# A change to a kernel

A Trainium2 kernel in raw Bass. Each change is traced through the code before it is run; then its result is given, and at the end why.

## The inputs

From the reference program:

~~~python
D_MODEL = 1024
BATCH = 1
SEQ = 512
DEPTH = 1
N_META = 16
ATT_HEADS = 8
ATT_HEAD_DIM = D_MODEL // 16
ATT_WIDTH = ATT_HEADS * ATT_HEAD_DIM
KV_LATENT = D_MODEL // 8
IDX_HEADS = 4
IDX_DIM = D_MODEL // 16
TOPK_MAX = 256
Q_BLOCK = 128
ML_HEADS = 4
ML_V_DIM = D_MODEL // 8
ML_QK_DIM = ML_V_DIM // 2
ML_WIDTH = ML_HEADS * ML_V_DIM
ML_CHUNK = 64
CONV_WIDTH = 4
GATE_SOFTCAP = 15.0
M_INIT = -1e30
D_FF = ((8 * D_MODEL // 3 + 255) // 256) * 256
LN_EPS = 1e-5
IN_SIZES = (ATT_WIDTH, KV_LATENT, IDX_HEADS * IDX_DIM, IDX_DIM, IDX_HEADS,
            2 * ML_HEADS * ML_QK_DIM, ML_WIDTH, ML_WIDTH, ML_HEADS, ML_HEADS)
D_IN = sum(IN_SIZES)
kernel_name = "hymba_dsa_mlstm_macaron_deepnorm"
_drawn_inputs = setup_inputs
def setup_inputs(seed: int = 0) -> dict:
    key = jax.random.key(seed)
    ks = jax.random.split(key, 24)
    beta = (8 * DEPTH) ** -0.25
    f32 = jnp.float32
    def nrm(k, shape, scale):
        return jax.random.normal(k, shape, f32) * scale
    return {
        "x": nrm(ks[0], (BATCH, SEQ, D_MODEL), 1.0),
        "meta_tokens": nrm(ks[1], (N_META, D_MODEL), 1.0),
        "ln1_g": 1.0 + nrm(ks[2], (DEPTH, D_MODEL), 0.02),
        "ln1_b": nrm(ks[3], (DEPTH, D_MODEL), 0.02),
        "ffn1_w_gate": nrm(ks[4], (DEPTH, D_MODEL, D_FF), D_MODEL ** -0.5),
        "ffn1_w_up": nrm(ks[5], (DEPTH, D_MODEL, D_FF), D_MODEL ** -0.5),
        "ffn1_w_down": nrm(ks[6], (DEPTH, D_FF, D_MODEL), D_FF ** -0.5 * beta),
        "w_in": nrm(ks[7], (DEPTH, D_MODEL, D_IN), D_MODEL ** -0.5),
        "w_uk": nrm(ks[8], (DEPTH, ATT_HEADS, ATT_HEAD_DIM, KV_LATENT), ATT_HEAD_DIM ** -0.5),
        "w_uv": nrm(ks[9], (DEPTH, ATT_HEADS, KV_LATENT, ATT_HEAD_DIM), KV_LATENT ** -0.5),
        "kv_norm_g": 1.0 + nrm(ks[10], (DEPTH, KV_LATENT), 0.02),
        "conv_w": nrm(ks[11], (DEPTH, CONV_WIDTH, 2 * ML_HEADS * ML_QK_DIM), CONV_WIDTH ** -0.5),
        "b_igate": nrm(ks[12], (DEPTH, ML_HEADS), 0.1),
        "b_fgate": jnp.linspace(3.0, 6.0, ML_HEADS, dtype=f32)[None, :] + nrm(ks[13], (DEPTH, ML_HEADS), 0.1),
        "ml_norm_g": 1.0 + nrm(ks[14], (DEPTH, ML_WIDTH), 0.02),
        "w_out": nrm(ks[15], (DEPTH, D_MODEL, D_MODEL), D_MODEL ** -0.5 * beta),
        "ln2_g": 1.0 + nrm(ks[16], (DEPTH, D_MODEL), 0.02),
        "ln2_b": nrm(ks[17], (DEPTH, D_MODEL), 0.02),
        "ffn2_w_gate": nrm(ks[18], (DEPTH, D_MODEL, D_FF), D_MODEL ** -0.5),
        "ffn2_w_up": nrm(ks[19], (DEPTH, D_MODEL, D_FF), D_MODEL ** -0.5),
        "ffn2_w_down": nrm(ks[20], (DEPTH, D_FF, D_MODEL), D_FF ** -0.5 * beta),
        "ln3_g": 1.0 + nrm(ks[21], (DEPTH, D_MODEL), 0.02),
        "ln3_b": nrm(ks[22], (DEPTH, D_MODEL), 0.02),
    }
def setup_inputs(seed=0):
    import zlib
    import numpy as np
    out = dict(_drawn_inputs(seed))
    spreads = {}
    factors = {'kv_norm_g': 8.0,
     'b_igate': 64.0,
     'ml_norm_g': 44.838,
     'ln2_g': 2.832,
     'ln2_b': 2.835,
     'ln3_g': 7.568,
     'ln3_b': 7.78}
    for name, (base, spread) in spreads.items():
        noise = np.random.default_rng([zlib.crc32(name.encode()), seed]).standard_normal(out[name].shape)
        drawn = base * np.exp(spread * noise) if base else spread * noise
        out[name] = __import__('jax').numpy.asarray(drawn.astype(out[name].dtype))
    for name, factor in factors.items():
        out[name] = (out[name] * factor).astype(out[name].dtype)
    return out
~~~

## The kernel

This version passes the check below. Parts that the changes do not touch are left out, as marked.

~~~python
from contextlib import ExitStack
import numpy as np
import concourse.bass as bass
from concourse import mybir
F32 = mybir.dt.float32
F32R = mybir.dt.float32r
ALU = mybir.AluOpType
ACT = mybir.ActivationFunctionType
AX = mybir.AxisListType
P = 128
D = 1024
KT = D // P
N_META = 16
SEQ = 512
T = N_META + SEQ
# ... lines 16 to 29 left out
START = [0] + [N_META + P * j for j in range(4)]
ROWS = [N_META] + [P] * 4
NT = len(START)
END = [s + r for s, r in zip(START, ROWS)]
# ... lines 34 to 62 left out
DROPS = END[1] - TOPK
def build(nc, a, out):
    ctx = ExitStack()
    with ctx:
        def sb(name, shape, dt=F32, scope=ctx):
            return scope.enter_context(nc.sbuf_tensor(name, shape, dt))
        def sem(name):
            return ctx.enter_context(nc.semaphore(name))
        ps = ctx.enter_context(nc.psum_tensor("ps", [P, 8, 512], F32))
# ... lines 72 to 84 left out
        def cols(v, p):
            return halves(v) if p == 0 else v[:, N_META:T]
        def flat(v, p):
            return v if p == 0 else v[:, N_META:T]
        def bank(b, p):
            return pair(b) if p == 0 else ps[:, b, :]
        def moving(v, p):
            if p == 0:
                return [(e, HT, v[:, e * HT:(e + 1) * HT]) for e in range(2)]
            return [(0, SEQ, v[:, N_META:T])]
        def halves(v):
            return v.rearrange("p (b n) -> p b n", b=2)
        def part(v, p, e):
            return v[:, e * HT:(e + 1) * HT] if p == 0 else v[:, N_META + e * HALF_SEQ:N_META + (e + 1) * HALF_SEQ]
        def part_bank(b, p, e):
            return ps[:, b + e, 0:(HT, HALF_SEQ)[p]]
        def parts(v, p):
            return halves(v) if p == 0 else halves(v[:, N_META:T])
# ... lines 103 to 106 left out
        xl = sb("xl", [P, KT, T], F32R, split_scope)
        with ExitStack() as s:
            xin = sb("xin", [P, NT, D], F32, s)
        with ExitStack() as s:
            hh = sb("hh", [P, FT, T], F32R, s)
            hl = sb("hl", [P, FT, T], F32R, s)
        with ExitStack() as s:
            qi = sb("qi", [P, 4, T], F32, s)
            qa = sb("qa", [P, 4, T], F32, s)
            ql = sb("ql", [P, ATT_H, T], F32, s)
            ct = sb("ct", [P, T], F32, s)
            cs = sb("cs", [P, NT, 256], F32, s)
            wuk = sb("wuk", [P, 4, LAT], F32, s)
            wuv = sb("wuv", [P, ATT_H, ATT_D], F32, s)
            qk = sb("qk", [P, 4, T], F32, s)
            upad = sb("upad", [P, 4 * (T + CONV - 1)], F32, s)
            v1 = sb("v1", [P, NT, ML_H, VW], F32, s)
            sg = sb("sg", [P, 4, T], F32, s)
            sc = sb("sc", [P, sum(END[1:])], F32, s)
            rows = sb("rows", [P, 2, T], F32, s)
            kvg = sb("kvg", [P, LAT], F32, s)
            bg = sb("bg", [P, 8], F32, s)
# ... lines 129 to 134 stand in the diff
            crms = sb("crms", [P, 2, NT], F32, s)
            smax = sb("smax", [P, NT, ATT_H], F32, s)
            nmax = sb("nmax", [P, NT, ATT_H], F32, s)
            rsum = sb("rsum", [P, NT, ATT_H], F32, s)
            rinv = sb("rinv", [P, NT, ATT_H], F32, s)
            bst = sb("bst", [P, ML_H * 4, 6], F32, s)
            mv = sb("mv", [P, ML_H * 4, 2], F32, s)
            mls = sb("mls", [P, 3, ML_H * 4], F32, s)
        split_scope.close()
        with ExitStack() as s:
            zrow = sb("zrow", [P, 4, D], F32, s)
            gb = sb("gb", [P, 2, D], F32, s)
        bst3 = sil[:, 0, 0:4 * KT * 6].rearrange("p (j n) -> p j n", j=4)
        mv3 = sil[:, 0, 192:200].rearrange("p (j n) -> p j n", j=4)
        sd3, rstd3 = sil[:, 0, 200:204], sil[:, 0, 204:208]
        SC_OFF = [None] + [sum(END[1:j]) for j in range(1, NT)]
        kit = qi[:, 2, :]
        wt_flat = ql[:, :, :].rearrange("p h t -> p (h t)")
        TP0 = [0]
        for G in range(GROUPS):
            TP0.append(TP0[-1] + G // 2 + 2)
        sel = wt_flat[:, 0:4 * P]
        selp = wt_flat[:, 4 * P:6 * P]
        esp = wt_flat[:, 6 * P:6 * P + 2 * SEQ].rearrange("p (c q) -> p c q", c=2)
        qs = wt_flat[:, 6 * P + 2 * SEQ:6 * P + 4 * SEQ].rearrange("p (c q) -> p c q", c=2)
        st = wt_flat[:, 6 * P + 4 * SEQ:6 * P + 4 * SEQ + 8 * VW].rearrange("p (j c v) -> p j c v", j=4, c=2)
# ... lines 161 to 164 left out
        e_arg, k_arg = sil[0:4, 0, :], sil[0:4, 1, :]
# ... lines 166 to 173 left out
        ig_row, lf_row = ht[0:4, 0, :], ht[0:4, 1, :]
        def yml(h):
            return (ht if h < 2 else rows)[:, h % 2, N_META:T]
        def turned_head(h):
            return ps[:, 5 + 2 * (h % 2), :]
        b_row, m_row = rows[0:4, 0, :], rows[0:4, 1, :]
# ... lines 180 to 207 left out
        par_in = sem("par_in")
        pad_ready = sem("pad_ready")
        idx_done = sem("idx_done")
        relu_done = sem("relu_done")
        acc_done = sem("acc_done")
        idx_masked = sem("idx_masked")
        keep_ready = sem("keep_ready")
        bias_ready = sem("bias_ready")
        mask_ready = sem("mask_ready")
        dv = sem("dv")
        ac = sem("ac")
        pl = sem("pl")
        c_ms = sem("c_ms")
        c_sd = sem("c_sd")
        c_ready = sem("c_ready")
        ct_turned = sem("ct_turned")
        ct_ready = sem("ct_ready")
        ki_turned = sem("ki_turned")
        ki_ready = sem("ki_ready")
        gate_in = sem("gate_in")
        gate_act = sem("gate_act")
# ... lines 229 to 234 stand in the diff
        qk_ready = sem("qk_ready")
        nm_spread = sem("nm_spread")
        esp_spread = sem("esp_spread")
        esp_ready = sem("esp_ready")
        qs_ready = sem("qs_ready")
        kt_turned = sem("kt_turned")
        kw_ready = sem("kw_ready")
        inc_done = sem("inc_done")
        st_ready = sem("st_ready")
        wt_ready = sem("wt_ready")
        arg_done = sem("arg_done")
        exp_done = sem("exp_done")
        s_turned = sem("s_turned")
        wt_masked = sem("wt_masked")
        num_done = sem("num_done")
        num_copied = sem("num_copied")
        ml_var = sem("ml_var")
        ml_sd = sem("ml_sd")
        hn_ready = sem("hn_ready")
        hn_turned = sem("hn_turned")
        yml_ready = sem("yml_ready")
# ... lines 256 to 314 left out
        def _(sp):
            w_in = kview(a["w_in"])
            w_out = kview(a["w_out"])
            def load_inputs(c):
                w = slice(c * (D // 2), (c + 1) * (D // 2))
                sp.dma_start(xin[0:N_META, 0, w], a["meta_tokens"][:, w]).then_inc(rows_in[c], 16)
# ... lines 321 to 324 left out
            def load_gate_up(p, s, f, u, first=False):
# ... lines 326 to 328 left out
                if first and s == 0:
                    load_inputs(0)
                    for m, w in enumerate((g, v)):
                        sp.dma_start(dst[:, m, 0:4], w[:, 0:4, bass.ts(f, P)]).then_inc(first_in[m], 16)
                    load_inputs(1)
                    for m, w in enumerate((g, v)):
# ... lines 335 to 410 left out
        def _(pool):
            n_pl = [0]
            def link(ins):
                n_pl[0] += 1
                ins.then_inc(pl, 1)
                pool.wait_ge(pl, n_pl[0])
            def constants():
                link(pool.memset(ident[:, :], 0.0))
                pool.affine_select(out=ident[:, :], in_=ident[:, :], compare_op=ALU.not_equal, fill=1.0,
                                   base=0, pattern=[[-1, P]], channel_multiplier=1).then_inc(const_ready, 1)
                pool.memset(mean_w[:, :], 1.0 / D).then_inc(const_ready, 1)
            def x_lo(k, hi_sem, n, done, p):
                pool.wait_ge(hi_sem, n)
                pool.tensor_tensor(flat(xl[:, k, :], p), flat(x[:, k, :], p), flat(xh[:, k, :], p).bitcast(F32), ALU.subtract)\
                    .then_inc(done, 1)
            def sums(p):
# ... lines 427 to 437 left out
                def add(m, sq_slot, n):
                    pool.wait_ge(s["z_done"], n)
                    pool.tensor_tensor(zs, zs, flat(x[:, m, :], p), ALU.add).then_inc(s["zsum_done"], 1)
                    pool.wait_ge(s["sq_done"], n)
                    pool.tensor_tensor(ss, ss, flat(sil[:, sq_slot, :], p), ALU.add).then_inc(s["sums_done"], 1)
                    pool.wait_ge(s["zsum_done"], n)
                    pool.wait_ge(s["sums_done"], n + 2)
                if p != 1:
                    with pool.Fori(0, KT // 2 - 1) as i:
                        for e in range(2):
                            add(2 * i + e, e, 2 * i + (e + 1))
                    add(KT - 2, 0, KT - 1)
                    return
                for m in range(KT - 1):
                    add(m, m % 2, m + 1)
            def norm_lo(p):
                for k in range(KT - OWN_LO):
                    x_lo(k, F[p]["aff_done"], k + 1, F[p]["split_done"], p)
            def mix_lo(n):
                u = MIX0 + n
                pool.wait_ge(w_hi, u + 1)
                pool.tensor_tensor(wlo[:, u % 2, :], wraw[:, u % 2, :], whi[:, u % 2, :].bitcast(F32), ALU.subtract)\
                    .then_inc(w_lo, 1)
            def mixer():
                pool.wait_ge(w_lo, MIX0)
                mix_lo(0)
# ... lines 464 to 477 stand in the diff
                                   base=DROPS - P, pattern=[[-8, 2], [-1, 8]], channel_multiplier=1)\
                    .then_inc(keep_ready, 1)
                norm_lo(0)
                pool.wait_ge(w_lo, MIX0 + 2)
                mix_lo(2)
                for j in range(1, NT):
                    pool.wait_ge(acc_done, 4 * j)
                    d = sc[:, SC_OFF[j] + START[j]:SC_OFF[j] + END[j]]
                    pool.affine_select(out=d, in_=d, compare_op=ALU.is_ge, fill=-MASKED if j == 1 else MASKED, base=0,
                                       pattern=[[-1, P]], channel_multiplier=1).then_inc(idx_masked, 1)
                def causal_mask(j):
                    pool.wait_ge(bias_ready, j)
                    d = sc[:, SC_OFF[j] + START[j]:SC_OFF[j] + END[j]]
                    pool.affine_select(out=d, in_=d, compare_op=ALU.is_ge, fill=UNPICKED, base=0,
                                       pattern=[[-1, P]], channel_multiplier=1).then_inc(mask_ready, 1)
                def decay_mask(h):
                    pool.wait_ge(exp_done, h + 1)
# ... lines 495 to 500 stand in the diff
                mix_lo(7)
                decay_mask(0)
                decay_mask(1)
                causal_mask(2)
                mix_lo(8)
                decay_mask(2)
                decay_mask(3)
                mix_lo(9)
                causal_mask(3)
                mix_lo(N_PROJ)
                causal_mask(NT - 1)
                for h in range(ML_H):
                    pool.wait_ge(yml_hi, h + 1)
                    pool.tensor_tensor(xl[:, 4 + h, N_META:T], yml(h), xh[:, 4 + h, N_META:T].bitcast(F32),
                                       ALU.subtract)\
                        .then_inc(yml_lo, 1)
                mix_lo(N_PROJ + 1)
            constants()
            for k in range(KT):
                if k not in X_OWN:
                    x_lo(k, xin_hi, k + 1, x_split, 0)
# ... lines 522 to 525 left out
            for n, q in enumerate(SHARED_ROWS):
                pool.wait_ge(scaled, n + 1)
                v = half_row(zrow, q)
                pool.tensor_tensor(v, v, gb[:, 1, (q % 2) * 512:(q % 2 + 1) * 512], ALU.add).then_inc(out_pool, 1)
        @block.scalar
        def _(act):
            n_ac = [0]
            def link(ins):
                n_ac[0] += 1
                ins.then_inc(ac, 1)
                act.wait_ge(ac, n_ac[0])
            def hi(u, s, width, late, first=False):
# ... lines 538 to 540 left out
                act.activation(whi[:, s, 0:width], wraw[:, s, 0:width], ACT.Copy).then_inc(w_hi, 1)
            def input_hi():
                for k in range(KT):
                    if k in (0, 2):
                        act.wait_ge(first_in[k // 2], 16)
                        act.activation(first_part(whi, k // 2), first_part(wraw, k // 2), ACT.Copy).then_inc(first_hi, 1)
                    if k == KT // 2:
                        act.wait_ge(raw_in[0], 32)
                        act.activation(second_parts(whi), second_parts(wraw), ACT.Copy).then_inc(w_hi, 1)
# ... lines 550 to 552 left out
                    act.activation(xh[:, k, :], x[:, k, :], ACT.Copy).then_inc(xin_hi, 1)
            def ffn(p):
                s, u0, late = F[p], UNIT0[p], p > 0
                def hidden(f, e, first):
# ... lines 557 to 561 left out
                    act.activation(flat(hh[:, f, :], p), flat(ht[:, e, :], p), ACT.Copy).then_inc(s["hh_done"], 1)
# ... lines 563 to 589 left out
            def last_rows(t):
                act.wait_ge(z_turned, KT + t)
                act.activation(zrow[:, 2 * t:2 * t + 2, D - P:D], ps[:, 5 + t, 0:HALF_SEQ].rearrange("p (j c) -> p j c", j=2),
                               ACT.Copy).then_inc(z_copied, 1)
                act.wait_ge(var3_done, t + 1)
                act.activation(sd3[:, 2 * t:2 * t + 2], mv3[:, 2 * t:2 * t + 2, 1], ACT.Sqrt).then_inc(sd3_done, 1)
            def copy_rows(m, e):
                act.wait_ge(z_turned, m + 1)
                act.activation(zrow[:, :, bass.ts(m, P)], ps[:, 4 + e, :].rearrange("p (j c) -> p j c", j=4), ACT.Copy)\
# ... lines 599 to 632 left out
            def proj_out(n, src, dst, func=ACT.Copy):
                filled(act, n)
                act.activation(dst, src, func).then_inc(proj_evac, 1)
            def mixer():
                for c in range(2):
                    proj_out(c, ps[:, 2 * c, :], qi[:, c, N_META:T])
                hi(MIX0 + 2, 0, UW, False)
                for n, (j0, j1) in ((2, (0, 4)), (3, (4, 5))):
# ... lines 641 to 643 left out
                    act.activation(halves(dst) if n == 2 else dst, src, ACT.Copy).then_inc(proj_evac, 1)
                hi(MIX0 + 3, 1, UW, True)
                act.wait_ge(c_ms, 1)
                act.activation(crms[:, 1, :], crms[:, 0, :], ACT.Sqrt).then_inc(c_sd, 1)
                for c in range(2):
                    act.wait_ge(ki_turned, c + 1)
                    r = slice(64 * c, 64 * c + 64)
                    act.activation(kit[r, 0:END[3]], ps[r, 4 + 2 * c, 0:END[3]], ACT.Copy)
                    act.activation(kit[r, END[3]:T], ps[r, 5 + 2 * c, 0:P], ACT.Copy).then_inc(ki_ready, 1)
                proj_out(4, ps[:, 0, :], qa[:, 0, N_META:T])
                for k in range(4 * (NT - 1)):
                    j = 1 + k // 4
                    act.wait_ge(idx_done, k + 1)
                    if k >= 2:
                        act.wait_ge(acc_done, k - 1)
                    src = keys(ROWS[j], END[j], 4 + 2 * (k % 2))
                    dst = like_keys(sil[0:ROWS[j], k % 2, 0:END[j]], END[j])
                    act.activation(dst, src, ACT.Relu).then_inc(relu_done, 1)
                act.wait_ge(gate_in, 1)
                link(act.activation(gate[:, :, :], gate[:, :, :], ACT.Tanh, scale=1.0 / SOFTCAP))
                link(act.activation(gate2[:, :, :], gate[:, :, 4:8], ACT.Exp, scale=-SOFTCAP))
                act.activation(gate2[:, :, :], gate2[:, :, :], ACT.Ln, bias=1.0).then_inc(gate_act, 1)
                proj_out(5, ps[:, 2, :], qa[:, 1, N_META:T])
                act.wait_ge(ct_turned, 1)
# ... lines 668 to 676 stand in the diff
                        proj_out(2 * n + c, pair(2 * c), halves(up[:, 2 * (n - 4) + c, CONV - 1:CONV - 1 + T]))
                    hi(MIX0 + n + 2, n % 2, UW, True)
                def v_out(n, part):
                    h0 = 2 * (n - 6)
                    if part == 0:
                        proj_out(2 * n, ps[:, 0:2, :].rearrange("p b (j h v) -> p (b j) h v", j=2, h=2),
                                 v1[:, 0:4, h0:h0 + 2, 0:ML_DV])
                    else:
                        proj_out(2 * n + 1, ps[:, 2, 0:256].rearrange("p (h v) -> p h v", h=2),
                                 v1[:, 4, h0:h0 + 2, 0:ML_DV])
                        hi(MIX0 + n + 2, n % 2, UW, True)
                def o_out(use):
                    proj_out(use, ps[:, 2 * (use % 2), :], sg[:, use - 16, N_META:T], ACT.Sigmoid)
                def silu_qk(c):
                    act.wait_ge(conv_done, c + 1)
                    act.activation(qk[:, c, :], qk[:, c, :], ACT.Silu).then_inc(qk_ready, 1)
                def decays(h):
                    act.wait_ge(nm_spread, h + 1)
                    for j in range(1, NT):
                        act.activation(wts[:, j - 1, place[h], :], ps[:, 5 + h % 2, (j - 1) * P:j * P], ACT.Relu,
                                       bias=tok[:, j, h:h + 1], scale=-1.0).then_inc(arg_done, 1)
                    act.wait_ge(arg_done, 4 * (h + 1))
                    act.activation(wts[:, :, place[h], :], wts[:, :, place[h], :], ACT.Exp, scale=-1.0).then_inc(exp_done, 1)
                def copy_num(j):
                    for c, b in ((0, 4), (1, 7)):
                        act.wait_ge(num_done, 2 * (j - 1) + c + 1)
                        act.activation(nums[:, c::2, j - 1, :], ps[:, b, 0:2 * VW].rearrange("p (h v) -> p h v", h=2),
                                       ACT.Copy).then_inc(num_copied, 1)
# ... lines 705 to 707 left out
                act.activation(tok[:, :, 0:4], tt[:, :, 0:4], ACT.Copy, scale=-1.0).then_inc(tok_ready, 1)
# ... lines 709 to 734 left out
                for h in range(QL_DVE, ATT_H):
                    act.wait_ge(ql_done, h + 1)
                    act.activation(ql[:, h, N_META:T], ps[:, 4 + h % 4, :], ACT.Copy).then_inc(ql_ready, 1)
# ... lines 738 to 745 left out
            def mlstm_hi(h):
                act.wait_ge(yml_ready, h + 1)
                act.activation(xh[:, 4 + h, N_META:T], yml(h), ACT.Copy).then_inc(yml_hi, 1)
            def attention():
# ... lines 750 to 761 left out
                def copy_odd(G, tiles):
                    for i in tiles:
                        t = TP0[G] + i
                        if t % 2 == 1:
# ... lines 766 to 768 left out
                            act.activation(pt_flat[0:ROWS[i], 512:1024], ps[0:ROWS[i], 1, :], ACT.Copy)\
                                .then_inc(pt_odd, 1)
                late = None
                for G in range(GROUPS + 1):
# ... lines 773 to 780 left out
                    if G >= 1:
# ... lines 782 to 786 left out
                        act.activation(olt[g], ps[:, 3, :], ACT.Copy).then_inc(ol_ready, 1)
# ... lines 788 to 795 left out
            def att_hi(j):
                act.wait_ge(yt_turned, j)
                act.activation(xh[:, 0:4, START[j]:END[j]], ps[:, 2, :].rearrange("p (c r) -> p c r", c=4),
                               ACT.Copy).then_inc(ya_hi, 1)
# ... lines 800 to 808 left out
            for q in SHARED_ROWS:
                act.wait_ge(centred, q + 1)
                v = half_row(zrow, q)
                act.activation(v, v, ACT.Copy, scale=rstd3[:, q // 2:q // 2 + 1]).then_inc(scaled, 1)
        @block.tensor
        def _(pe):
            def split_product(s, col, k, b, first, last, data, p=0, passes=(0, 1, 2)):
                w_h, w_l = whi[:, s, col:col + P], wlo[:, s, col:col + P]
                a_h, a_l = data
                for n, (w, v) in enumerate(((w_h, a_h), (w_l, a_h), (w_h, a_l))):
# ... lines 819 to 829 left out
            def turn(k):
# ... lines 831 to 835 left out
                for j in range(NT):
                    dst = ps[:, b, START[j]:END[j]] if j < 4 else ps[:, b + 1, 0:P]
                    tp = pe.transpose(dst, xin[0:ROWS[j], j, k * P:(k + 1) * P], ident[0:ROWS[j], 0:ROWS[j]])
                tp.then_inc(x_turned, 1)
            def ffn(p):
# ... lines 841 to 909 left out
                def turn_z(m, b, n):
# ... lines 911 to 913 left out
                    for j in range(4):
                        mm = pe.transpose(ps[:, b, j * P:(j + 1) * P], ht[:, b - 4, START[j + 1]:END[j + 1]], ident[:, :])
# ... lines 916 to 952 left out
            def last_out_by_tokens():
                s = (MIX0 + MIX_UNITS - 1) % 2
                for e in range(2):
                    tokens = slice(N_META + e * HALF_SEQ, N_META + (e + 1) * HALF_SEQ)
# ... lines 957 to 965 left out
            def down_by_tokens(u, turn_z):
                s = F[2]
                def turn_half(t):
                    pe.wait_ge(s["z_done"], KT + t)
                    for j in (2 * t, 2 * t + 1):
                        mm = pe.transpose(ps[:, 5 + t, (j % 2) * P:(j % 2 + 1) * P], ht[:, 1, START[j + 1]:END[j + 1]],
                                          ident[:, :])
                    mm.then_inc(z_turned, 1)
                for t in range(2):
                    t0 = N_META + t * HALF_SEQ
# ... lines 976 to 1012 left out
            def by_token(dst, j, w_h, w_l, low_slot=None):
                t0 = START[j]
                for passes in ((0, 1), (2,)) if low_slot is not None else ((0, 1, 2),):
                    if 2 in passes and low_slot is not None:
                        pe.wait_ge(w_lo, low_slot + 1)
                    for k in range(KT):
                        v_h, v_l = xh[:, k, t0:t0 + P], xl[:, k, t0:t0 + P]
                        for n, (v, w) in enumerate(((v_h, w_h(k)), (v_l, w_h(k)), (v_h, w_l(k)))):
# ... lines 1021 to 1043 left out
            def mixer():
# ... lines 1045 to 1064 left out
                for c in range(2):
                    for j in range(NT):
                        b, o = (4 + 2 * c, START[j]) if j < 4 else (5 + 2 * c, 0)
# ... lines 1068 to 1075 left out
                for k in range(4 * (NT - 1)):
# ... lines 1077 to 1081 left out
                    for e in range(cols):
                        w = n // cols
                        mm = pe.matmul(ps[0:ROWS[j], 4 + 2 * (k % 2) + e, 0:w], qi[r0:r0 + 64, h // 2, START[j]:END[j]],
# ... lines 1085 to 1091 left out
                bank_pair_free(6)
                by_feature(3, 6, 0, 1)
                pe.wait_ge(relu_done, 4 * (NT - 1))
                pe.wait_ge(c_ready, 1)
                for j in range(NT):
                    dst = ps[:, 4, START[j]:END[j]] if j < 4 else ps[:, 5, 0:P]
                    mm = pe.transpose(dst, cmat[0:ROWS[j], j, :], ident[0:ROWS[j], 0:ROWS[j]])
                mm.then_inc(ct_turned, 1)
                pe.wait_ge(gate_act, 1)
                def turn_rows(src, b):
                    for j in range(NT):
                        dst = ps[0:4, b, START[j]:END[j]] if j < 4 else ps[0:4, b + 1, 0:P]
                        mm = pe.transpose(dst, src[0:ROWS[j], j, 0:4], ident[0:ROWS[j], 0:ROWS[j]])
                    mm.then_inc(row_turned, 1)
                turn_rows(gate, 6)
                pe.wait_ge(ct_ready, 1)
                turn_rows(gate2, 4)
                bank_pair_free(7)
                by_feature(3, 7, 1, 1)
                unit(4)
                pe.wait_ge(row_ready, 1)
                for j in range(NT):
# ... lines 1114 to 1122 stand in the diff
                pe.wait_ge(tok_ready, 2)
                spread(1)
                unit_v(6)
                turn_keys()
                spread(2)
                spread(3)
                unit_v(7)
                state_steps()
                o_half(16)
                scores(1)
                o_half(17)
                scores(2)
                numerators(1)
                o_half(18, 0, 4)
                scores(3)
                numerators(2)
                o_half(18, 4, KT)
                scores(4)
                numerators(3)
                o_half(19, 0, 4)
                numerators(4)
                o_half(19, 4, KT)
# ... lines 1145 to 1155 left out
                        out_product(n, c, ATT_K, False)
            MLSTM_K, ATT_K = (4, 5, 6, 7), (0, 1, 2, 3)
            def out_product(n, c, ks, first):
                m = 2 * (n - N_PROJ) + c
                s = (MIX0 + n) % 2
                if first:
                    pe.wait_ge(w_lo, MIX0 + n + 1)
                    if m >= 4:
                        pe.wait_ge(F[1]["z_done"], m - 3)
                for k in ks:
                    mm = split_product(s, k * 256 + c * P, k, 4 + m % 4, first and k == ks[0], not first and k == ks[-1], X, 1)
                if not first:
                    mm.then_inc(w_used if c else half_done, 1)
            def o_half(use, k0=0, k1=KT):
                n, c = 8 + (use - 16) // 2, use % 2
                if k0 == 0:
                    pe.wait_ge(w_lo, MIX0 + n + 1)
                    bank_pair_free(use)
                for k in range(k0, k1):
                    mm = split_product((MIX0 + n) % 2, k * 256 + c * P, k, 2 * c, k == 0, k == KT - 1, X, 1)
                if k1 == KT:
                    mm.then_inc(w_used if c else half_done, 1)
# ... lines 1178 to 1184 stand in the diff
                pe.wait_ge(qk_ready, 4)
                for i in range(4):
                    for c in range(2):
                        o = (i % 2) * 256 + c * P
                        mm = pe.transpose(ps[0:ROWS[i], 4 + 3 * (i // 2), o:o + P], qk[:, 2 + c, START[i]:END[i]], ident[:, :])
                    if i % 2:
                        mm.then_inc(kt_turned, 1)
            def step_at(i, c):
                return (4 + 3 * c, i * VW) if i < 3 else (3, c * VW)
            def state_steps():
                pe.wait_ge(kw_ready, 4)
                pe.wait_ge(proj_evac, 16)
                for i in range(4):
                    for h in range(ML_H):
                        b, o = step_at(i, h // 2)
                        r0 = 64 * (h % 2)
                        mm = pe.matmul(ps[r0:r0 + 64, b, o:o + VW], kw[0:ROWS[i], i, h * 64:(h + 1) * 64],
                                       v1[0:ROWS[i], i, h, :], start=True, stop=True)
                    mm.then_inc(inc_done, 1)
            def scores(j):
                if j == 1:
# ... lines 1206 to 1208 left out
                for h in range(ML_H):
                    r0 = 64 * (h % 2)
                    mm = pe.matmul(ps[:, 5 + h % 2, (h // 2) * P:(h // 2 + 1) * P], qk[r0:r0 + 64, 2 + h // 2, START[j]:END[j]],
                                   qk[r0:r0 + 64, h // 2, START[j]:END[j]], start=True, stop=True)
# ... lines 1213 to 1235 left out
            def lat_queries():
                pe.wait_ge(wt_ready, 4)
                pe.wait_ge(par_in, 16 * 5)
                for h in range(ATT_H):
# ... lines 1240 to 1244 left out
                    pe.matmul(ps[:, 4 + h % 4, :], wuk[r0:r0 + 64, h // 2, :], qa[r0:r0 + 64, h // 2, N_META:T],
                              start=True, stop=True).then_inc(ql_done, 1)
            def turn_mlstm(heads):
                for h in heads:
# ... lines 1249 to 1256 left out
            def attention():
                def scores(k):
# ... lines 1259 to 1268 left out
                    for e in range(parts):
                        mm = pe.matmul(ps[:, 4 + 2 * (k % 2) + e, 0:w], ql[:, h, START[j]:END[j]],
                                       ct[:, e * w:(e + 1) * w], start=True, stop=True)
                    mm.then_inc(s_done, 1)
                def turn(G, i):
# ... lines 1274 to 1280 left out
                    for q in range(4):
                        mm = pe.transpose(ps[0:ROWS[i], t % 2, q * P:(q + 1) * P], pbuf[G % 2][:, q, START[i]:END[i]],
# ... lines 1283 to 1344 left out
        def _(dve):
            n_dv = [0]
            def link(ins):
                n_dv[0] += 1
                ins.then_inc(dv, 1)
                dve.wait_ge(dv, n_dv[0])
            def lo(u, s, width):
                dve.wait_ge(w_hi, u + 1)
                dve.tensor_tensor(wlo[:, s, 0:width], wraw[:, s, 0:width], whi[:, s, 0:width].bitcast(F32), ALU.subtract)\
                    .then_inc(w_lo, 1)
            def inputs():
# ... lines 1356 to 1360 left out
                def first_low(m):
                    dve.wait_ge(first_hi, m + 1)
                    dve.tensor_tensor(first_part(wlo, m), first_part(wraw, m), first_part(whi, m).bitcast(F32), ALU.subtract)\
                        .then_inc(first_lo, 1)
                def x_low(k):
                    dve.wait_ge(xin_hi, k + 1)
                    dve.tensor_tensor(xl[:, k, :], x[:, k, :], xh[:, k, :].bitcast(F32), ALU.subtract).then_inc(x_own, 1)
# ... lines 1368 to 1378 left out
                dve.tensor_tensor(second_parts(wlo), second_parts(wraw), second_parts(whi).bitcast(F32), ALU.subtract)\
# ... lines 1380 to 1384 left out
            def residual(p, m, b, c):
# ... lines 1386 to 1392 left out
                dve.scalar_tensor_tensor(ht[:, b // 2, N_META:T] if p == 2 else z, bank(b, p), c, z, ALU.mult, ALU.add)\
                    .then_inc(F[p]["z_done"], 1)
            def ffn(p):
                s, u0 = F[p], UNIT0[p]
                def hidden(f, e):
# ... lines 1398 to 1402 left out
                    dve.tensor_tensor(flat(hl[:, f, :], p), flat(ht[:, e, :], p), flat(hh[:, f, :], p).bitcast(F32), ALU.subtract)\
# ... lines 1404 to 1450 left out
            def norm_rows():
                def last_residual(t):
# ... lines 1453 to 1457 left out
                    w = slice(N_META + t * HALF_SEQ, N_META + (t + 1) * HALF_SEQ)
                    dve.scalar_tensor_tensor(ht[:, 1, w], ps[:, 2 + t, 0:HALF_SEQ], 0.5 / ALPHA, x[:, KT - 1, w],
                                             ALU.mult, ALU.add).then_inc(F[2]["z_done"], 1)
                def variance(t):
# ... lines 1462 to 1465 left out
                    for j in (2 * t, 2 * t + 1):
                        ins = dve.bn_aggr(mv3[:, j, :], bst3[:, j, :])
                    link(ins)
                    v = mv3[:, 2 * t:2 * t + 2, 1]
                    dve.tensor_scalar(v, v, EPS / ALPHA ** 2, None, ALU.add).then_inc(var3_done, 1)
# ... lines 1471 to 1473 left out
                def centre(q):
                    v = half_row(zrow, q)
                    dve.scalar_tensor_tensor(v, v, mv3[:, q // 2, 0:1], gain(q), ALU.subtract, ALU.mult).then_inc(centred, 1)
                def finish(q):
# ... lines 1478 to 1480 left out
                    dve.scalar_tensor_tensor(v, v, rstd3[:, q // 2:q // 2 + 1], offset(q), ALU.mult, ALU.add)\
# ... lines 1482 to 1505 left out
            def norm(p):
# ... lines 1507 to 1509 left out
                def last_residual(e):
# ... lines 1511 to 1515 left out
                    dve.scalar_tensor_tensor(z, part_bank(2 if p == 0 else 0, p, e), 0.5 / ALPHA if p == 0 else 1.0 / ALPHA, z,
                                             ALU.mult, ALU.add).then_inc(s["z_done"], 1)
                def variance(e):
# ... lines 1519 to 1521 left out
                    dve.tensor_tensor(var, var, part(sil[:, 0, :], p, e), ALU.subtract).then_inc(s["var_done"], 1)
                    dve.wait_ge(s["var_done"], e + 1)
                    dve.tensor_scalar(var, var, eps, eps, ALU.add, ALU.max).then_inc(s["varc_done"], 1)
# ... lines 1525 to 1527 left out
                def centre(z, mean):
                    dve.tensor_tensor(z, z, mean, ALU.subtract).then_inc(s["sub_done"], 1)
# ... lines 1530 to 1536 left out
                def half_scales(e):
                    dve.wait_ge(s["rstd_done"], e + 1)
                    for k in range(early):
                        ins = scale(part(x[:, k, :], p, e), part_bank(6, p, e))
                        if e == 1:
                            ins.then_inc(s["norm_done"], 1)
# ... lines 1543 to 1569 left out
                for q in range(KT - OWN_LO, KT):
                    b = vec[:, V_B[p] + q:V_B[p] + q + 1]
                    dve.wait_ge(s["hi_done"], q + 1)
                    dve.scalar_tensor_tensor(flat(xl[:, q, :], p), flat(x[:, q, :], p), b,
                                             flat(xh[:, q, :], p).bitcast(F32), ALU.add, ALU.subtract)                        .then_inc(s["own_done"], 1)
            def index_scores():
                dve.wait_ge(proj_evac, 4)
                link(dve.tensor_scalar(wi[:, :, :], cs[:, :, S_WI:S_WI + 4], IDX_SCALE, None, ALU.mult))
                dve.wait_ge(par_in, 16 * 5)
                dve.tensor_tensor(gate[:, :, :], cs[:, :, S_IF:S_IF + 8], bg[:, :].unsqueeze(1).broadcast_to([P, NT, 8]), ALU.add)\
                    .then_inc(gate_in, 1)
                sq = qk_flat[:, 0:NT * LAT].rearrange("p (j c) -> p j c", j=NT)
                link(dve.tensor_tensor(sq, cmat, cmat, ALU.mult))
                link(dve.tensor_reduce(crms[:, 0, :], sq, AX.X, ALU.add))
                dve.tensor_scalar(crms[:, 0, :], crms[:, 0, :], 1.0 / LAT, EPS, ALU.mult, ALU.add).then_inc(c_ms, 1)
# ... lines 1585 to 1588 left out
                link(dve.reciprocal(crms[:, 0, :], crms[:, 1, :]))
                link(dve.tensor_tensor(cmat, cmat, crms[:, 0, :].unsqueeze(2).broadcast_to([P, NT, LAT]), ALU.mult))
                dve.tensor_tensor(cmat, cmat, kvg[:, :].unsqueeze(1).broadcast_to([P, NT, LAT]), ALU.mult).then_inc(c_ready, 1)
                for k in range(4 * (NT - 1)):
# ... lines 1593 to 1598 left out
                    else:
                        dve.wait_ge(acc_done, k)
                        dve.scalar_tensor_tensor(dst, src, wi[:, j, h:h + 1], dst, ALU.mult, ALU.add).then_inc(acc_done, 1)
            def drop_lowest():
                w = sc[:, SC_OFF[1]:SC_OFF[1] + END[1]]
                back = sil[:, 0, 0:END[1]]
                dve.wait_ge(idx_masked, 1)
                dve.wait_ge(keep_ready, 1)
                link(dve.tensor_scalar(back, w[:, ::-1], -1.0, None, ALU.mult))
                for r in range(2):
                    link(dve.max(top8[:, r, :], back))
                    link(dve.tensor_tensor(top8[:, r, :], top8[:, r, :], keep8[:, r, :], ALU.max))
                    link(dve.match_replace(back, top8[:, r, :], back, TAKEN))
                dve.tensor_scalar(w, back[:, ::-1], (MASKED + TAKEN) / 2, UNPICKED, ALU.is_lt, ALU.mult).then_inc(bias_ready, 1)
            def select(j, r0=0, r1=TOPK // 8):
                w = sc[:, SC_OFF[j]:SC_OFF[j] + END[j]]
                dve.wait_ge(idx_masked, j)
                for r in range(r0, r1):
                    link(dve.max(top8[:, r % 2, :], w))
                    link(dve.match_replace(w, top8[:, r % 2, :], w, TAKEN))
                if r1 == TOPK // 8:
                    dve.tensor_scalar(w, w, (MASKED + TAKEN) / 2, UNPICKED, ALU.is_gt, ALU.mult).then_inc(bias_ready, 1)
            def gate_rows():
                link(dve.memset(m_row, 0.0))
                def fetch(row, b, c):
                    dve.tensor_scalar(row[:, 0:END[3]], ps[0:4, b, 0:END[3]], c, None, ALU.mult)
                    return dve.tensor_scalar(row[:, END[3]:T], ps[0:4, b + 1, 0:P], c, None, ALU.mult)
                dve.wait_ge(row_turned, 1)
                link(fetch(ig_row, 6, SOFTCAP))
                dve.wait_ge(row_turned, 2)
                link(fetch(lf_row, 4, -1.0))
                dve.wait_ge(w_lo, MIX0 + 4)
                lo(MIX0 + 4, 0, UW)
                link(dve.tensor_tensor_scan(b_row, lf_row, m_row, 0.0, ALU.add, ALU.add))
                link(dve.tensor_tensor(ig_row, ig_row, b_row, ALU.subtract))
# ... lines 1634 to 1641 stand in the diff
                dve.scalar_tensor_tensor(b_row, b_row, -1.0, m_row, ALU.mult, ALU.subtract).then_inc(row_ready, 1)
            def convolve(tiles):
                for c in tiles:
                    dve.wait_ge(proj_evac, 8 + c + 1)
                    for t in range(CONV):
                        tap = vec[:, V_CONV + 4 * t + c:V_CONV + 4 * t + c + 1]
                        src = up[:, c, t:t + T]
                        if t == 0:
                            ins = dve.tensor_scalar(qk[:, c, :], src, tap, None, ALU.mult)
                        else:
                            ins = dve.scalar_tensor_tensor(qk[:, c, :], src, tap, qk[:, c, :], ALU.mult, ALU.add)
                        if t < CONV - 1:
                            link(ins)
                    ins.then_inc(conv_done, 1)
            def decayed_queries():
                dve.wait_ge(esp_ready, 2)
                for c in range(2):
                    dve.wait_ge(qk_ready, c + 1)
                    dve.tensor_tensor(qs[:, c, :], qk[:, c, N_META:T], esp[:, c, :], ALU.mult).then_inc(qs_ready, 1)
            def decayed_keys():
                for i in range(4):
                    R = ROWS[i]
# ... lines 1664 to 1669 left out
            def states():
                dve.wait_ge(inc_done, 4)
                for c in range(2):
                    link(dve.tensor_copy(st[:, 0, c, :], ps[:, 4 + 3 * c, 0:VW]))
                for j in range(1, 4):
                    for c in range(2):
                        b, o = (4 + 3 * c, j * VW) if j < 3 else (3, c * VW)
                        e = END[j] - 1 - N_META
                        ins = dve.scalar_tensor_tensor(st[:, j, c, :], st[:, j - 1, c, :], esp[:, c, e:e + 1],
                                                       ps[:, b, o:o + VW], ALU.mult, ALU.add)
                        if j < 3:
                            link(ins)
                ins.then_inc(st_ready, 1)
# ... lines 1683 to 1693 left out
            def mlstm_norm():
# ... lines 1695 to 1707 left out
                link(dve.scalar_tensor_tensor(hj(mls[:, 0, :]), den, -1.0, den, ALU.mult, ALU.max))
                link(dve.tensor_tensor(hj(mls[:, 0, :]), hj(mls[:, 0, :]), em, ALU.max))
                link(dve.reciprocal(mls[:, 1, :], mls[:, 0, :]))
                link(dve.tensor_tensor(mls[:, 0, :], mls[:, 1, :], mls[:, 1, :], ALU.mult))
                link(dve.tensor_tensor(mls[:, 0, :], mls[:, 0, :], mv[:, :, 1], ALU.mult))
                dve.tensor_scalar(mls[:, 0, :], mls[:, 0, :], EPS, None, ALU.add).then_inc(ml_var, 1)
                for h in range(QL_DVE):
                    dve.wait_ge(ql_done, h + 1)
                    dve.tensor_copy(ql[:, h, N_META:T], ps[:, 4 + h % 4, :]).then_inc(ql_own, 1)
                dve.wait_ge(ml_sd, 1)
                link(dve.reciprocal(mls[:, 2, :], mls[:, 0, :]))
                link(dve.tensor_tensor(mls[:, 2, :], mls[:, 2, :], mls[:, 1, :], ALU.mult))
            def normed_mlstm(heads):
                for h in heads:
                    for j in range(4):
                        q = h * 4 + j
                        v = nums[:, h, j, 0:ML_DV]
                        ins = dve.tensor_scalar(v, v, mv[:, q, 0:1], mls[:, 2, q:q + 1], ALU.subtract, ALU.mult)
                    ins.then_inc(hn_ready, 1)
            def gated_mlstm(heads):
                for h in heads:
                    dve.wait_ge(hn_turned, h + 1)
                    g = vec[:, V_MLG + h:V_MLG + h + 1]
                    dve.scalar_tensor_tensor(yml(h), turned_head(h), g, sg[:, h, N_META:T], ALU.mult, ALU.mult)\
                        .then_inc(yml_ready, 1)
            def attention():
                def masked(k):
# ... lines 1735 to 1742 left out
                    dve.tensor_tensor_reduce(dst, keys(P, n, 4 + 2 * (k % 2)), msk, 1.0, -3.0e38, ALU.add, ALU.max,
# ... lines 1744 to 1747 left out
                def normalise(j):
                    dve.wait_ge(p_ready, ATT_H * j)
                    link(dve.reciprocal(rinv[:, j, :], rsum[:, j, :]))
# ... lines 1751 to 1756 left out
                def att_lo(j):
                    dve.wait_ge(ya_hi, j)
                    dve.tensor_tensor(xl[:, 0:4, START[j]:END[j]], ps[:, 2, :].rearrange("p (c r) -> p c r", c=4),
                                      xh[:, 0:4, START[j]:END[j]].bitcast(F32), ALU.subtract).then_inc(ya_lo, 1)
# ... lines 1761 to 1836 left out
~~~

## The check

Each version is built for the chip and then run in the instruction-level simulator with its race detector on. The run must end, and the outputs must be finite and agree with the reference within bounds. A version can fail by a data race, a semaphore race, a deadlock, NaN or inf, wrong values, a read of memory that it has not written, or a refusal by the build. The simulator fills memory that was never written with NaN and refuses most reads of bytes that still belong to an earlier tile.

## Change 1, to the kernel above

~~~diff
--- before.py
+++ after.py
@@ -129,6 +129,8 @@
             wi = sb("wi", [P, NT, IDX_H], F32, s)
             gate = sb("gate", [P, NT, 8], F32, s)
             gate2 = sb("gate2", [P, NT, 4], F32, s)
+            parted = sb("parted", [36, 2, T], F32R, s)
+            picks = sb("picks", [36, 6 * P], F32R, s)
             tok = sb("tok", [P, NT, 12], F32, s)
             top8 = sb("top8", [P, 2, 8], F32, s)
             keep8 = sb("keep8", [P, 2, 8], F32, s)
@@ -229,6 +231,10 @@
         row_turned = sem("row_turned")
         row_copied = sem("row_copied")
         row_ready = sem("row_ready")
+        arg_ready = sem("arg_ready")
+        parted_hi = sem("parted_hi")
+        parted_lo = sem("parted_lo")
+        picks_ready = sem("picks_ready")
         tok_turned = sem("tok_turned")
         tok_ready = sem("tok_ready")
         conv_done = sem("conv_done")
@@ -464,14 +470,15 @@
                 pool.wait_ge(w_used, FFN_UNITS)
                 pool.memset(up[:, :, 0:CONV - 1], 0.0).then_inc(pad_ready, 1)
                 link(pool.memset(sel, 0.0))
-                pool.affine_select(out=sel.rearrange("p (h n) -> p h n", h=4), in_=sel.rearrange("p (h n) -> p h n", h=4),
-                                   compare_op=ALU.not_equal, fill=1.0, base=0, pattern=[[-1, 4], [0, P]],
-                                   channel_multiplier=1).then_inc(pad_ready, 1)
                 link(pool.memset(selp, 0.0))
-                pool.affine_select(out=selp.rearrange("p (c e n) -> p c e n", c=2, e=2),
-                                   in_=selp.rearrange("p (c e n) -> p c e n", c=2, e=2),
-                                   compare_op=ALU.not_equal, fill=1.0, base=0, pattern=[[-2, 2], [-1, 2], [0, 64]],
-                                   channel_multiplier=1).then_inc(pad_ready, 1)
+                for r in (0, 32):
+                    heads = sel.rearrange("p (h n) -> p h n", h=4)
+                    link(pool.affine_select(out=heads, in_=heads, compare_op=ALU.not_equal, fill=1.0, base=-r,
+                                            pattern=[[-1, 4], [0, P]], channel_multiplier=1))
+                    pairs = selp.rearrange("p (c e n) -> p c e n", c=2, e=2)
+                    link(pool.affine_select(out=pairs, in_=pairs, compare_op=ALU.not_equal, fill=1.0, base=-r,
+                                            pattern=[[-2, 2], [-1, 2], [0, 64]], channel_multiplier=1))
+                pool.memset(wt_flat[0:36, 6 * P:6 * P + 2 * T], 0.0).then_inc(pad_ready, 2)
                 pool.memset(v1[:, :, :, ML_DV:VW], 1.0).then_inc(pad_ready, 1)
                 link(pool.memset(keep8[:, :, :], TAKEN))
                 pool.affine_select(out=keep8[:, :, :], in_=keep8[:, :, :], compare_op=ALU.is_ge, fill=ABSENT,
@@ -495,6 +502,12 @@
                     d = wts[:, :, place[h], :]
                     pool.affine_select(out=d, in_=d, compare_op=ALU.is_ge, fill=0.0, base=0,
                                        pattern=[[0, 4], [1, P]], channel_multiplier=-1).then_inc(wt_masked, 1)
+                pool.wait_ge(idx_masked, NT - 1)
+                for i, row in enumerate((e_arg, lf_row)):
+                    pool.wait_ge(parted_hi, i + 1)
+                    pool.tensor_tensor(parted[32:36, i, N_META:T], row[:, N_META:T], parted[0:4, i, N_META:T].bitcast(F32),
+                                       ALU.subtract).then_inc(parted_lo, 1)
+                    pool.wait_ge(parted_lo, i + 1)
                 pool.wait_ge(w_lo, MIX0 + 6)
                 mix_lo(6)
                 causal_mask(1)
@@ -668,9 +681,17 @@
                 act.activation(ct[:, 0:END[3]], ps[:, 4, 0:END[3]], ACT.Copy)
                 act.activation(ct[:, END[3]:T], ps[:, 5, 0:P], ACT.Copy).then_inc(ct_ready, 1)
                 hi(MIX0 + 4, 0, UW, False)
+                act.wait_ge(pad_ready, 3)
+                act.activation(picks[:, :], wt_flat[0:36, 0:6 * P], ACT.Copy).then_inc(picks_ready, 1)
+                act.activation(parted[:, :, :], wt_flat[0:36, 6 * P:6 * P + 2 * T].rearrange("p (i t) -> p i t", i=2), ACT.Copy)\
+                    .then_inc(picks_ready, 1)
                 for c in range(2):
                     proj_out(6 + c, ps[:, 2 * c, :], qa[:, 2 + c, N_META:T])
                 hi(MIX0 + 5, 1, UW, True)
+                for i, row in enumerate((e_arg, lf_row)):
+                    act.wait_ge(arg_ready, 1)
+                    act.wait_ge(picks_ready, 2)
+                    act.activation(parted[0:4, i, N_META:T], row[:, N_META:T], ACT.Copy).then_inc(parted_hi, 1)
                 act.wait_ge(pad_ready, 1)
                 def qk_out(n):
                     for c in range(2):
@@ -1114,9 +1135,10 @@
                     for c, src in ((0, ig_row), (4, b_row), (8, k_arg)):
                         mm = pe.transpose(ps[:, 6, 12 * j + c:12 * j + c + 4], src[:, START[j]:START[j] + P], ident[0:4, 0:4])
                 mm.then_inc(tok_turned, 1)
+                pe.wait_ge(parted_lo, 2)
                 pe.wait_ge(pad_ready, 4)
                 for c, b in ((0, 4), (1, 7)):
-                    pe.matmul(ps[:, b, :], selp[0:4, c * P:(c + 1) * P], e_arg[:, N_META:T], start=True, stop=True)\
+                    pe.matmul(ps[:, b, :], picks[:, (4 + c) * P:(5 + c) * P], parted[:, 0, N_META:T], start=True, stop=True)\
                         .then_inc(esp_spread, 1)
                 spread(0)
                 unit(5)
@@ -1178,7 +1200,7 @@
             def spread(h):
                 if h >= 2:
                     pe.wait_ge(arg_done, 4 * (h - 1))
-                pe.matmul(ps[:, 5 + h % 2, :], sel[0:4, h * P:(h + 1) * P], lf_row[:, N_META:T], start=True, stop=True)\
+                pe.matmul(ps[:, 5 + h % 2, :], picks[:, h * P:(h + 1) * P], parted[:, 1, N_META:T], start=True, stop=True)\
                     .then_inc(nm_spread, 1)
             def turn_keys():
                 pe.wait_ge(esp_ready, 2)
@@ -1634,8 +1656,9 @@
                 link(dve.tensor_tensor_scan(m_row, ig_row, ig_row, -1.0e30, ALU.max, ALU.max))
                 link(dve.tensor_scalar(lf_row, m_row, -1.0, None, ALU.mult))
                 for j in range(1, NT):
-                    dve.tensor_scalar(e_arg[:, START[j]:END[j]], lf_row[:, START[j]:END[j]], m_row[:, START[j] - 1:START[j]],
-                                      None, ALU.add)
+                    ins = dve.tensor_scalar(e_arg[:, START[j]:END[j]], lf_row[:, START[j]:END[j]],
+                                            m_row[:, START[j] - 1:START[j]], None, ALU.add)
+                ins.then_inc(arg_ready, 1)
                 for j in range(NT):
                     dve.tensor_scalar(k_arg[:, START[j]:END[j]], ig_row[:, START[j]:END[j]], lf_row[:, END[j] - 1:END[j]],
                                       None, ALU.add)
~~~

### Trace

1. Hunks in order.
   - Allocation adds `parted` [36,2,528] F32R and `picks` [36,768] F32R.
   - Semaphores `arg_ready`, `parted_hi`, `parted_lo`, `picks_ready` are new.
   - Pool setup builds `sel`/`selp` ones at rows r+h for r = 0 and 32, zeroes `wt_flat[0:36, 768:1824]` and regroups `pad_ready`.
   - Pool `mixer` gets two subtractions into `parted[32:36]`.
   - ACT copies `picks`, zero-fills `parted` and writes the two high parts.
   - PE waits `parted_lo` and uses `picks`/`parted` into banks 4 and 7; `spread` does so into banks 5 and 6.
   - DVE increments `arg_ready` on the last `e_arg` piece.

2. Space. `parted` takes 2·528·4 = 4224 B and `picks` 3072 B, together 7296 B.
   - Mixer scope before: qi 8448, qa 8448, ql 16896, ct 2112, cs 5120, wuk and wuv 4096, qk 8448, upad 8496, v1 about 10320 (VW taken as 129), sg 8448, sc 5376, rows 4224, and small ones near 2616. The sum is about 93048, now 100344.
   - The FFN scope needs 2·22·528·4 = 92928, so the mixer scope sets the peak.
   - Outside: x, xh and xl are 50688; ht and sil, read as two slots each, 8448; three weight buffers read as 2×2048 words, 49152; ident and mean_w near 1 KiB; `vec` is small.
   - That gives roughly 209.8 thousand bytes against about 208 KiB. The declarations at 72 to 84 and 103 to 106 are left out, so the total is not exact. The printed evidence shows a fit with about 3 KiB left, and this stays a residual risk.

3. Selection patterns. With `base=-r, pattern=[[-1,4],[0,P]], channel_multiplier=1` the value is p − h − r, so fill 1.0 lands at p = h for r = 0 and p = 32+h for r = 32. For `selp`, p − 2c − e − r hits p = 2c+e and 32+2c+e. The first pass's ones survive the second, because `not_equal` keeps every nonzero position. Each select reads its predecessor's output, possibly from another Q7 core; every one of the four is wrapped in `link`, which waits on `pl`.

4. `pad_ready` counts. Before: up 1, sel 1, selp 1, v1 1. Now: up 1, zero memset 2, v1 1, total 4, which matches PE's `wait_ge(pad_ready, 4)`. Can ACT's wait for 3 be met without the zero memset? up and v1 give only 2, so no. `link` waits on the selects precede that memset, so 3 also covers `sel` and `selp`. ACT's `wait_ge(pad_ready, 1)` comes later and is already met by the wait for 3. Could zero+v1 reach 3 before up? up is issued first with several linked waits behind it, and the Trainium skill ("PSUM — Partial Sum Buffer") calls the GpSimd queue strict FIFO. The core-skew warning of "GPSIMD Engine Reference" concerns cores running ahead, but an increment comes only when all eight are done, and the linked select after up puts every core past it.

5. An increment of 2 on a compute instruction: the overview page of the Trainium skill lists compute semaphores as stepping by 1. Nothing printed shows a refusal of 2, and no wait needs the value between. This is a second residual risk.

6. Does the zero region collide? 768:1824 covers all of `esp` (768:1792) and the first 32 columns of `qs`. ACT reads it after `pad_ready` 3. `esp` is filled only after `esp_spread`, and PE reaches that after `parted_lo` 2, hence after `parted_hi`, hence after ACT waited `picks_ready` 2. DVE writes `qs` after `esp_ready`. The read precedes both writes. On the earlier side, Pool starts after `w_used` FFN_UNITS, the same guard under which `sel` was written.

7. First reads of the new buffers. `picks` is copied whole from `wt_flat[0:36, 0:768]`, set on all rows. `parted` is copied whole as zeros, 1056 words viewed as 2×528. ACT then waits `picks_ready` 2 before writing `parted[0:4, i, 16:528]`, so the write-after-write is ordered. Pool writes rows 32 to 35 after `parted_hi` i+1. Rows 4 to 31 hold zero in both operands. No NaN enters the K = 36 contraction.

8. Source rows. `arg_ready` sits on the j = 4 piece; pieces for 16:144, 144:272, 272:400 were issued earlier on the strict-FIFO Vector queue. `lf_row` was linked before them. Afterwards DVE only reads `lf_row`, writes `k_arg` (the other `sil` slot) and then `b_row`. Later overwrites of `e_arg` that were ordered after PE's `esp_spread` remain so, since PE now waits `parted_lo` 2, which follows both the ACT and Pool reads. The DVE call order is left out.

9. Operands. Pool reads two SBUF inputs both starting at partition 0 and writes at 32, a quadrant boundary; neither is PSUM. F32R outputs from Pool and ACT already occur for `xl` and `xh`. Matmul: stationary [36,128] F32R, moving [36,512] F32R, output 512 fp32 columns in one bank. `picks` columns (4+c)·128 = 512 and 640 are `selp`; h·128 is `sel`.

10. Values. Each output is 1·hi + 1·lo. The lo part is the residue of the rounded hi, so the reduced matmul format costs only a residue of the residue. Signs are unchanged.

11. Deadlock. Pool now waits for ACT, which needs `arg_ready`.
   - ACT reaches it after `proj_out(6)`, `proj_out(7)` and `hi(MIX0+5)`.
   - PE supplies use 7 after `ct_ready`, which ACT gives before `picks`; `hi(MIX0+5)` needs slot 1, released by unit 3.
   - DVE needs `row_turned` 2, available after `gate_act` and `ct_ready`, plus `w_hi` for unit 4, issued before `picks`.
   - Selection needs `idx_masked` up to 4 and `keep_ready`, both issued by Pool earlier. Pool's following work, `mix_lo(6)` and `causal_mask(1)`, feeds none of these. PE's `row_ready` comes from DVE without ACT's high parts.
   No cycle appears in the printed lines.

12. Weighing. The riskiest new access is the staging of zeros in `esp`/`qs` storage; it is closed by `picks_ready` 2, then `parted_hi`, `parted_lo` and `esp_spread`. What remains is the unseen space total and the step of 2. The forecast is a pass.

Verdict before the run: it passes the check (chance of passing: 77 in 100).

### Result

The version passed the check. It also gave the right result on a Trainium2 chip.

## Why change 1 passed

A near version failed with a data race:

~~~text
RaceCondition: Serialization hazard (Pool instruction with Q7 core 2 writing SBUF partitions 32-47 then Pool instruction with Q7 core 0 writing SBUF partitions 32-47): the earlier instruction is Pool instruction #51 and engine Pool is only synchronized with Pool instructions through #48 when the current instruction issues; two Q7 cores both reading, or both writing, the same 16 SBUF partitions at the same time can corrupt data and hang the Pool engine (seen on trn2 hardware). Make the Pool engine wait for the earlier instruction's completion before it issues the current one.
Earlier instruction:
[cut]
~~~

From that version to this one:

~~~diff
--- before.py
+++ after.py
@@ -503,8 +503,10 @@
                     pool.affine_select(out=d, in_=d, compare_op=ALU.is_ge, fill=0.0, base=0,
                                        pattern=[[0, 4], [1, P]], channel_multiplier=-1).then_inc(wt_masked, 1)
+                pool.wait_ge(idx_masked, NT - 1)
                 for i, row in enumerate((e_arg, lf_row)):
                     pool.wait_ge(parted_hi, i + 1)
                     pool.tensor_tensor(parted[32:36, i, N_META:T], row[:, N_META:T], parted[0:4, i, N_META:T].bitcast(F32),
                                        ALU.subtract).then_inc(parted_lo, 1)
+                    pool.wait_ge(parted_lo, i + 1)
                 pool.wait_ge(w_lo, MIX0 + 6)
                 mix_lo(6)
~~~

The change could most easily break at Pool's write to `parted[32:36, i, N_META:T]`. A Pool instruction counts its Q7 cores from the operand's start partition, so here core 0 writes partitions 32-47. In an instruction that starts at 0, core 2 writes them. The message states the rule: two cores must not both write, or both read, the same 16 partitions at once, and Pool's own order does not prevent it.

The near version lacks two waits. Its message has core 2 writing 32-47 in Pool instruction #51, then core 0 writing there, with Pool synchronized only through #48. The earlier one is likely the last `affine_select` on `d`, issued just before with `idx_masked`; the message as printed does not name it. `parted_hi` follows ACT and DVE work that does not need that select, so it orders nothing here. `pool.wait_ge(idx_masked, NT - 1)` waits for 4, all four selects.

`pool.wait_ge(parted_lo, i + 1)` guards the other side: by the same rule, `mix_lo(6)` writes all partitions of one `wlo` slot with core 2 on 32-47. No run of a version with only one of the waits is shown. No chip run of the near version is shown either, though the message calls the hazard seen on trn2. This version passed on both.

The trace in hindsight. No step found the deciding hazard. Step 9 saw that Pool "writes at 32, a quadrant boundary" but tested only legality, and step 11 read `idx_masked` only for deadlock. The pass was reached through ordering and deadlock checks that mostly hold. Step 3 is false in "Each select reads its predecessor's output": `sel` and `selp` alternate, so the r = 0 `selp` select reads the `selp` memset and each r = 32 select reads a result two instructions back. Its "possibly from another Q7 core" does not hold either: these memsets and selects all start at partition 0, so each core reads only what it wrote itself. Step 12 names the zero staging as riskiest; the near run shows the write at partition 32 was. Step 2's outer buffers and step 8's call order rest on left-out lines. The result settles the doubts on space and on the increment of 2.

To carry over. When a Pool compute instruction is added whose operand starts at a nonzero partition, count its Q7 cores from that start and check that a completion wait or an explicit drain on Pool separates it from Pool instructions, before and after, in which another core also reads, or also writes, the same 16 partitions.
